# PSUM bank hand-over from the attention projection to the output projection in a two-layer hybrid transformer trunk

A Trainium2 kernel in raw Bass, reviewed for correctness before it was run.

## The reference

~~~python
import jax, jax.numpy as jnp
from jax import lax
import numpy as np
D_MODEL = 1024
BATCH = 1
SEQ = 256
DEPTH = 2
N_META = 16
N_HEADS = 16
N_KV_HEADS = 4
HEAD_DIM = 64
GQA_GROUP = N_HEADS // N_KV_HEADS
WINDOW = 128
BLOCK = 128
FRONT_PAD = (-N_META) % BLOCK
POOL_WINDOWS = (2, 4, 8, 16)
N_POOL_GROUPS = len(POOL_WINDOWS)
POOL_GROUP_DIM = D_MODEL // 8
POOL_DIM = N_POOL_GROUPS * POOL_GROUP_DIM
Q_DIM = N_HEADS * HEAD_DIM
KV_DIM = N_KV_HEADS * HEAD_DIM
IN_COLS = POOL_DIM + Q_DIM + 2 * KV_DIM + 2 * D_MODEL
SPLITS = [POOL_DIM, POOL_DIM + Q_DIM, POOL_DIM + Q_DIM + KV_DIM,
          POOL_DIM + Q_DIM + 2 * KV_DIM, POOL_DIM + Q_DIM + 2 * KV_DIM + D_MODEL]
D_FF = ((8 * D_MODEL // 3 + 127) // 128) * 128
RMS_EPS = 1e-6
NEG_INF = -1e30
FFN1_PRE, FFN1_POST, MIX_PRE, MIX_POST, FFN2_PRE, FFN2_POST = range(6)
kernel_name = "hybrid_pool_swa_gated_macaron"
def rmsnorm(x, g):
    xf = x.astype(jnp.float32)
    y = xf * lax.rsqrt(jnp.mean(xf * xf, axis=-1, keepdims=True) + RMS_EPS)
    return (y * g.astype(jnp.float32)).astype(x.dtype)
def swiglu(x, w_in, w_out):
    gate, up = jnp.split(x @ w_in, 2, axis=-1)
    return (jax.nn.silu(gate) * up) @ w_out
def alibi_slopes():
    m = 2.0 ** (-8.0 * np.arange(1, N_HEADS + 1) / N_HEADS)
    return jnp.asarray(m, dtype=jnp.float32).reshape(N_KV_HEADS, GQA_GROUP)
def pool_mixer(u, w_grp, scale, w_proj):
    B, L, _ = u.shape
    ug = u.reshape(B, L, N_POOL_GROUPS, POOL_GROUP_DIM)
    cs = jnp.cumsum(ug.astype(jnp.float32), axis=1)
    cs = jnp.pad(cs, ((0, 0), (1, 0), (0, 0), (0, 0)))
    t1 = jnp.arange(1, L + 1, dtype=jnp.int32)[:, None]
    win = jnp.asarray(POOL_WINDOWS, dtype=jnp.int32)[None, :]
    lag = jnp.maximum(t1 - win, 0)
    lagged = cs[:, lag, jnp.arange(N_POOL_GROUPS)[None, :], :]
    count = jnp.minimum(t1, win).astype(jnp.float32)
    pooled = (cs[:, 1:] - lagged) / count[None, :, :, None]
    mixed = (pooled - ug.astype(jnp.float32)).astype(u.dtype)
    mixed = jnp.einsum('blgc,gcd->blgd', mixed, w_grp).reshape(B, L, POOL_DIM) * scale
    return mixed @ w_proj
def swa_attention(q, k, v, sinks):
    B, L = q.shape[0], q.shape[1]
    Lp = L + FRONT_PAD
    nb = Lp // BLOCK
    padf = lambda a: jnp.pad(a, ((0, 0), (FRONT_PAD, 0), (0, 0), (0, 0)))
    qb = padf(q).reshape(B, nb, BLOCK, N_KV_HEADS, GQA_GROUP, HEAD_DIM)
    kb = padf(k).reshape(B, nb, BLOCK, N_KV_HEADS, HEAD_DIM)
    vb = padf(v).reshape(B, nb, BLOCK, N_KV_HEADS, HEAD_DIM)
    shift = lambda a: jnp.concatenate([jnp.zeros_like(a[:, :1]), a[:, :-1]], axis=1)
    kk = jnp.concatenate([shift(kb), kb], axis=2)
    vv = jnp.concatenate([shift(vb), vb], axis=2)
    k_meta, v_meta = k[:, :N_META], v[:, :N_META]
    scale = HEAD_DIM ** -0.5
    s_band = jnp.einsum('bnqkgd,bnskd->bnkgqs', qb, kk,
                        preferred_element_type=jnp.float32) * scale
    s_meta = jnp.einsum('bnqkgd,bmkd->bnkgqm', qb, k_meta,
                        preferred_element_type=jnp.float32) * scale
    q_pos = jnp.arange(Lp, dtype=jnp.int32).reshape(nb, BLOCK)
    k_pos = (jnp.arange(nb, dtype=jnp.int32)[:, None] - 1) * BLOCK + jnp.arange(2 * BLOCK, dtype=jnp.int32)[None, :]
    dist = q_pos[:, :, None] - k_pos[:, None, :]
    band_ok = (dist >= 0) & (dist < WINDOW) & (k_pos[:, None, :] >= FRONT_PAD)
    alibi_d = jnp.where(k_pos[:, None, :] >= FRONT_PAD + N_META, dist, 0).astype(jnp.float32)
    slopes = alibi_slopes()
    bias_band = jnp.where(band_ok[:, None, None],
                          -slopes[None, :, :, None, None] * alibi_d[:, None, None],
                          NEG_INF)
    s_band = s_band + bias_band[None]
    meta_pos = FRONT_PAD + jnp.arange(N_META, dtype=jnp.int32)
    meta_ok = (q_pos[:, :, None] - meta_pos[None, None, :]) >= WINDOW
    s_meta = jnp.where(meta_ok[None, :, None, None], s_meta, NEG_INF)
    sink = sinks.astype(jnp.float32).reshape(N_KV_HEADS, GQA_GROUP)[None, None, :, :, None, None]
    sink = jnp.broadcast_to(sink, s_band.shape[:-1] + (1,))
    logits = jnp.concatenate([s_band, s_meta, sink], axis=-1)
    probs = jax.nn.softmax(logits, axis=-1).astype(v.dtype)
    p_band = probs[..., :2 * BLOCK]
    p_meta = probs[..., 2 * BLOCK:2 * BLOCK + N_META]
    out = (jnp.einsum('bnkgqs,bnskd->bnqkgd', p_band, vv)
           + jnp.einsum('bnkgqm,bmkd->bnqkgd', p_meta, v_meta))
    return out.reshape(B, Lp, Q_DIM)[:, FRONT_PAD:]
def setup_inputs(seed: int = 0) -> dict:
    key = jax.random.key(seed)
    ks = jax.random.split(key, 13)
    nrm = lambda k, shape, fan_in: jax.random.normal(k, shape, jnp.float32) * (fan_in ** -0.5)
    x = jax.random.normal(ks[0], (BATCH, SEQ, D_MODEL), jnp.float32)
    meta_tokens = jax.random.normal(ks[1], (N_META, D_MODEL), jnp.float32)
    norm_g = 1.0 + 0.05 * jax.random.normal(ks[2], (DEPTH, 6, D_MODEL), jnp.float32)
    ffn_w_in = nrm(ks[3], (DEPTH, 2, D_MODEL, 2 * D_FF), D_MODEL)
    ffn_w_out = nrm(ks[4], (DEPTH, 2, D_FF, D_MODEL), D_FF)
    w_in = nrm(ks[5], (DEPTH, D_MODEL, IN_COLS), D_MODEL)
    pool_w_grp = nrm(ks[6], (DEPTH, N_POOL_GROUPS, POOL_GROUP_DIM, POOL_GROUP_DIM), POOL_GROUP_DIM)
    pool_scale = 1.0 + 0.05 * jax.random.normal(ks[7], (DEPTH, POOL_DIM), jnp.float32)
    w_pool_proj = nrm(ks[8], (DEPTH, POOL_DIM, D_MODEL), POOL_DIM)
    sinks = 0.5 * jax.random.normal(ks[9], (DEPTH, N_HEADS), jnp.float32)
    w_attn_proj = nrm(ks[10], (DEPTH, Q_DIM, D_MODEL), Q_DIM)
    w_o = nrm(ks[11], (DEPTH, D_MODEL, D_MODEL), D_MODEL)
    return {"x": x, "meta_tokens": meta_tokens, "norm_g": norm_g,
            "ffn_w_in": ffn_w_in, "ffn_w_out": ffn_w_out, "w_in": w_in,
            "pool_w_grp": pool_w_grp, "pool_scale": pool_scale,
            "w_pool_proj": w_pool_proj, "sinks": sinks,
            "w_attn_proj": w_attn_proj, "w_o": w_o}
def reference(x, meta_tokens, norm_g, ffn_w_in, ffn_w_out, w_in, pool_w_grp,
              pool_scale, w_pool_proj, sinks, w_attn_proj, w_o):
    B = x.shape[0]
    meta = jnp.broadcast_to(meta_tokens.astype(x.dtype)[None], (B, N_META, D_MODEL))
    h = jnp.concatenate([meta, x], axis=1)
    L = h.shape[1]
    for l in range(DEPTH):
        g = norm_g[l]
        h = h + 0.5 * rmsnorm(swiglu(rmsnorm(h, g[FFN1_PRE]), ffn_w_in[l, 0], ffn_w_out[l, 0]), g[FFN1_POST])
        hn = rmsnorm(h, g[MIX_PRE])
        u_pool, q, k, v, gate_pool, gate_attn = jnp.split(hn @ w_in[l], SPLITS, axis=-1)
        y_pool = pool_mixer(u_pool, pool_w_grp[l], pool_scale[l], w_pool_proj[l])
        attn = swa_attention(q.reshape(B, L, N_HEADS, HEAD_DIM),
                             k.reshape(B, L, N_KV_HEADS, HEAD_DIM),
                             v.reshape(B, L, N_KV_HEADS, HEAD_DIM), sinks[l])
        y_attn = attn @ w_attn_proj[l]
        merged = jax.nn.sigmoid(gate_pool) * y_pool + jax.nn.sigmoid(gate_attn) * y_attn
        h = h + rmsnorm(merged @ w_o[l], g[MIX_POST])
        h = h + 0.5 * rmsnorm(swiglu(rmsnorm(h, g[FFN2_PRE]), ffn_w_in[l, 1], ffn_w_out[l, 1]), g[FFN2_POST])
    return h[:, N_META:]
_drawn_inputs = setup_inputs
def setup_inputs(seed=0):
    import zlib
    import numpy as np
    out = dict(_drawn_inputs(seed))
    spreads = {}
    factors = {'sinks': 5.523}
    for name, (base, spread) in spreads.items():
        noise = np.random.default_rng([zlib.crc32(name.encode()), seed]).standard_normal(out[name].shape)
        drawn = base * np.exp(spread * noise) if base else spread * noise
        out[name] = __import__('jax').numpy.asarray(drawn.astype(out[name].dtype))
    for name, factor in factors.items():
        out[name] = (out[name] * factor).astype(out[name].dtype)
    return out
~~~

## The kernel before

This version failed with a data race:

~~~text
PsumBankConflict: PSUM bank conflict (core 0): PE WRITE(bank0) and the earlier DVE READ(bank0) both use PSUM bank 0, partitions 0-31, and nothing orders them: the earlier instruction is DVE instruction #356 and engine PE is only synchronized with DVE instructions through #355. Two engines may not access one 2048-byte PSUM bank within the same 32-partition quadrant at the same time, reads included and whether or not their bytes overlap (here partitions 0-127 on DVE and 0-127 on PE): the bank is one single-ported RAM per partition and the hardware does not arbitrate. On trn2 the NEFF runs to completion and NRT reports TRAINIUM_NC_ERROR_TYPE_PSUM_COLLISION (NRT_EXEC_COMPLETED_WITH_ERR, code 1004), a colliding read can return corrupted data and a colliding Activation or DVE write is mostly dropped; measured for every pairing of a PE write, an Activation read or write and a DVE read or write in one block, clean across quadrants and across banks. Order the two with a semaphore wait, or put them on different banks. (neuron-cc's scheduler fences such pairs, in a pass concourse does not run; Tile serializes the accesses to each PSUM bank.)
[cut]
~~~

Parts that the change does not touch are left out, as marked.

~~~python
from contextlib import ExitStack
import numpy as np
import concourse.bass as bass
from concourse import mybir
F32 = mybir.dt.float32
F32R = mybir.dt.float32r
ALU = mybir.AluOpType
ACT = mybir.ActivationFunctionType
AX_X = mybir.AxisListType.X
ds = bass.ds
P = 128
D = 1024
SEQ = 256
META = 16
T = META + SEQ
DEPTH = 2
HEADS, KV_HEADS, DH = 16, 4, 64
WINDOW = 128
POOL_WINDOWS = (2, 4, 8, 16)
GROUPS = len(POOL_WINDOWS)
POOL_DIM = GROUPS * P
Q_DIM = HEADS * DH
KV_DIM = KV_HEADS * DH
FF = ((8 * D // 3 + 127) // 128) * 128
EPS = 1e-6
KD = D // P
KF = FF // P
UW = 2 * P
RING = 4
OUT_K = (6, 5, 6, 5)
OUT_K0 = (0, 6, 11, 17)
B1, B2 = slice(META, META + P), slice(META + P, T)
BAND = T + META + P
FAR = 1e33
PAD = POOL_WINDOWS[-1]
U_FFN_IN = (0, 66)
U_FFN_OUT = (22, 88)
U_K, U_V, U_Q, U_POOL, U_GATE, U_PP, U_AP, U_WO = 38, 39, 40, 44, 46, 54, 58, 62
UNITS = 104
N_IN, N_OUT = FF * 2 // UW, 16
assert N_IN == 22 and sum(OUT_K) == KF and UNITS % RING == 0
T_FFN_IN, T_FFN_OUT = (0, 108), (44, 152)
T_KV, T_Q, T_POOL, T_GATE, T_PP, T_AP, T_WO = 52, 56, 64, 68, 84, 92, 100
TILES = 160
F_FFN_IN, F_FFN_OUT = (0, 54), (22, 76)
F_KV, F_Q, F_POOL, F_GATE, F_PP, F_AP, F_WO = 26, 28, 32, 34, 42, 46, 50
FINISHERS = 80
NORMS = 6
# ... lines 49 to 62 left out
def unit_dmas(u):
    return 2 if U_Q <= u < U_POOL else 4 if U_AP <= u < U_WO else 1
SLOT_DMAS = [sum(unit_dmas(u) for u in range(s, UNITS, RING)) for s in range(RING)]
def landed_at(u, layer, more=0):
    upto = sum(unit_dmas(v) for v in range(u % RING, u + 1, RING))
    return (layer * SLOT_DMAS[u % RING] + upto + more) * 16
def trunk(nc, x, meta_tokens, norm_g, ffn_w_in, ffn_w_out, w_in, pool_w_grp, pool_scale, w_pool_proj,
          sinks, w_attn_proj, w_o, geometry, out):
    with ExitStack() as ctx:
        def sb(name, shape, dt=F32):
            return ctx.enter_context(nc.sbuf_tensor(name, shape, dt))
        def sem(name):
            return ctx.enter_context(nc.semaphore(name))
# ... lines 76 to 78 left out
        h = sb("h", [P, KD, T])
        x_hi = sb("x_hi", [P, KD, T], F32R)
        x_lo = sb("x_lo", [P, KD, T], F32R)
        y = sb("y", [P, KD, T])
        sq = sb("sq", [P, 2, T])
# ... lines 84 to 132 left out
        bank = [ctx.enter_context(nc.psum_tensor(f"bank{b}", [P, 512], F32)) for b in range(8)]
        score_bank = (bank[2], bank[3])
        pT_bank, pTm_bank, o_bank, small = bank[4], bank[5], bank[6], bank[7]
        S_SUM, S_BC = 0, 128
# ... lines 137 to 170 left out
        biased = sem("biased")
        row_max = sem("row_max")
        neg_max = sem("neg_max")
        exp_done = sem("exp_done")
        den_ready = sem("den_ready")
        inv_ready = sem("inv_ready")
        p_ready = sem("p_ready")
        pT_done = sem("pT_done")
        pT_ready = sem("pT_ready")
        o_done = sem("o_done")
        ohi_ready = sem("ohi_ready")
        olo_ready = sem("olo_ready")
        tanh_done = sem("tanh_done")
        win_step = sem("win_step")
        win_done = sem("win_done")
        mixed_ready = sem("mixed_ready")
        grp_done = sem("grp_done")
        zhi_ready = sem("zhi_ready")
        zlo_ready = sem("zlo_ready")
        merged = sem("merged")
        final_T = sem("final_T")
        out_ready = sem("out_ready")
        def split_parts(u):
            s, n = u % RING, unit_k(u) * UW
            if not U_Q <= u < U_POOL:
                return [(raw[:, s, 0:n], w_hi[:, s, 0:n], w_lo[:, s, 0:n])]
            from_raw = raw[:, s, :].rearrange("p (k s t c) -> p t k s c", s=2, t=2, c=DH)
            to_hi, to_lo = (w[:, s, :].rearrange("p (k t s c) -> p t k s c", s=2, t=2, c=DH) for w in (w_hi, w_lo))
            return [(from_raw[:, t], to_hi[:, t], to_lo[:, t]) for t in range(2)]
        block = ctx.enter_context(nc.Block())
        WIN_STEPS = sum(g + 2 for g in range(GROUPS))
        @block.sync
        def _(sp):
            sp.dma_start(first_x, x[0].rearrange("(b p) d -> p b d", b=2)).then_inc(inputs_in, 16)
            sp.dma_start(first_meta, meta_tokens).then_inc(inputs_in, 16)
            sp.dma_start(first_rows[0:DEPTH * NORMS * KD, :], norm_g.rearrange("l n (k p) -> (l n k) p", p=P)
                         ).then_inc(inputs_in, 16)
            sp.dma_start(first_rows[DEPTH * NORMS * KD:n_rows, :], pool_scale.rearrange("l (g p) -> (l g) p", p=P)
                         ).then_inc(inputs_in, 16)
            sp.dma_start(geo[:, :], geometry).then_inc(inputs_in, 16)
            sp.dma_start(sink_all[:, :], sinks.rearrange("(o l) h -> o (l h)", o=1).to_broadcast([P, DEPTH * HEADS])
                         ).then_inc(inputs_in, 16)
            def slot_free(u, l, more=0):
                sp.wait_ge(lo_done, l * UNITS + u + 1 + more)
            def load(u, src, dst=None):
                s = u % RING
                to = raw[:, s, 0:unit_k(u) * UW].rearrange("p (k c) -> p k c", c=UW) if dst is None else dst
                sp.dma_start(to, src).then_inc(raw_landed[s], 16)
            def ffn_loads(l, f):
                w1 = ffn_w_in[ds(l, 1), f].rearrange("o (k p) n -> p (o k) n", p=P)
                w2 = ffn_w_out[ds(l, 1), f].rearrange("o (k p) n -> p (o k) n", p=P)
                u0 = U_FFN_IN[f]
                for j in range(2):
                    slot_free(u0 + j, l)
                    load(u0 + j, w1[:, :, j * FF:j * FF + UW])
                with sp.Fori(0, N_IN - 5, 4) as i:
                    for j in range(4):
                        slot_free(u0 + 2 + j, l, i)
                        load(u0 + 2 + j, w1[:, :, ds(i * (UW // 2) + (UW * (1 + j // 2) + j % 2 * FF), UW)])
                u0 = U_FFN_OUT[f]
                with sp.Fori(0, N_OUT - 3, 4) as i:
                    for j in range(4):
                        slot_free(u0 + j, l, i)
                        load(u0 + j, w2[:, OUT_K0[j]:OUT_K0[j] + OUT_K[j], ds(i * (UW // 4), UW)])
            with sp.Fori(0, DEPTH) as l:
                ffn_loads(l, 0)
                w = w_in[ds(l, 1)].rearrange("o (k p) n -> p (o k) n", p=P)
                q0, k0 = POOL_DIM, POOL_DIM + Q_DIM
                v0, g0 = k0 + KV_DIM, k0 + 2 * KV_DIM
                for u in range(U_K, U_PP):
                    slot_free(u, l)
                    if u == U_POOL:
                        sp.wait_ge(unit_done, l * UNITS + U_K + RING)
                        sp.dma_start(w_grp[:, :, :], pool_w_grp[ds(l, 1)].rearrange("o g c d -> c (o g) d")
                                     ).then_inc(w_grp_in, 16)
                    if U_Q <= u < U_POOL:
                        c = q0 + (8 * ((u - U_Q) // 2) + 2 * ((u - U_Q) % 2)) * DH
                        to = raw[:, u % RING, :].rearrange("p (k s c) -> p k s c", s=2, c=P)
                        for side in range(2):
                            load(u, w[:, :, c + side * 4 * DH:c + side * 4 * DH + P], to[:, :, side, :])
                    else:
                        c = (k0 if u == U_K else v0 if u == U_V else (u - U_POOL) * UW if u < U_GATE
                             else g0 + (u - U_GATE) * UW)
                        load(u, w[:, :, c:c + UW])
                wp = w_pool_proj[ds(l, 1)].rearrange("o (k p) n -> p (o k) n", p=P)
                for m in range(4):
                    slot_free(U_PP + m, l)
                    load(U_PP + m, wp[:, :, m * UW:(m + 1) * UW])
                wa = w_attn_proj[ds(l, 1)].rearrange("o (g s t f) n -> g s f (o t) n", g=2, s=2, t=4)
                for m in range(4):
                    u = U_AP + m
                    slot_free(u, l)
                    to = raw[:, u % RING, :].rearrange("p (g t c) -> p g t c", g=2, t=4)
                    for g in range(2):
                        for side in range(2):
                            load(u, wa[g, side, :, :, m * UW:(m + 1) * UW], to[side * DH:(side + 1) * DH, g])
                wo = w_o[ds(l, 1)].rearrange("o (k p) n -> p (o k) n", p=P)
                for m in range(4):
                    slot_free(U_WO + m, l)
                    load(U_WO + m, wo[:, :, m * UW:(m + 1) * UW])
                ffn_loads(l, 1)
            for b in range(2):
                sp.wait_ge(out_ready, 2 * b + 2)
                sp.dma_start(out[0, b * P:(b + 1) * P, :], out_sb[:, b, :]).then_inc(out_stored, 16)
            sp.wait_ge(out_stored, 32)
        @block.tensor
        def _(pe):
            pe.sem_inc(unit_done, RING)
            pe.sem_inc(ssq_done, 1)
            def weights(u, k, mt):
                s = u % RING
                return [w[:, s, k * UW + mt * P:k * UW + (mt + 1) * P] for w in (w_hi, w_lo)]
            def products(ps, w, a_hi, a_lo, start, stop):
                pe.matmul(ps[:, 0:T], w[0], a_hi, start=start, stop=False)
                pe.matmul(ps[:, 0:T], w[0], a_lo, start=False, stop=False)
                return pe.matmul(ps[:, 0:T], w[1], a_hi, start=False, stop=stop)
            def unit_split(u, l, more=0):
                pe.wait_ge(lo_done, l * UNITS + u + RING + 1 + more)
            def tile_free(t, l, lag, more=0):
                pe.wait_ge(tile_read, l * TILES + t - lag + 1 + more)
            def deep_pair(u, l, a_hi, a_lo, operand_ready, extra=None):
                unit_split(u, l)
                unit_split(u + 1, l)
                for k in range(KD):
                    operand_ready(k)
                    for c in range(4):
                        if k == KD - 1 and c == 2 and extra is not None:
                            extra()
                        last = products(bank[c], weights(u + c // 2, k, c % 2), a_hi[:, k, :], a_lo[:, k, :],
                                        k == 0, k == KD - 1)
                        if k == KD - 1:
                            last.then_inc(first_done if c % 2 == 0 else unit_done, 1)
            def unit_tile(u, l, mt, b, nk, a_hi, a_lo):
                for k in range(nk):
                    last = products(bank[b], weights(u, k, mt), a_hi[:, k, :], a_lo[:, k, :], k == 0, k == nk - 1)
                last.then_inc(first_done if mt == 0 else unit_done, 1)
            def unit(u, l, t, banks, lag, nk, a_hi, a_lo, more=0, more_t=0):
                unit_split(u, l, more)
                for mt in range(2):
                    tile_free(t + mt, l, lag, more_t)
                    unit_tile(u, l, mt, banks[mt], nk, a_hi, a_lo)
            def sum_squares(q, l):
                pe.wait_ge(acc_done, (l * NORMS + q + 1) * (KD - 2))
                pe.wait_ge(sq_done, (l * NORMS + q + 1) * KD)
                pe.wait_ge(r_ready, l * NORMS + q + 1)
                for b in range(3):
                    n = min(P, T - b * P)
                    o = small[0:n, S_SUM + b:S_SUM + b + 1]
                    pe.matmul(o, acc[:, b * P:b * P + n], ones[:, 0:1], start=True, stop=False)
                    last = pe.matmul(o, sq[:, 1, b * P:b * P + n], ones[:, 0:1], start=False, stop=True)
                last.then_inc(ssq_done, 1)
            def spread_rms(q, l):
                pe.wait_ge(rt_ready, l * NORMS + q + 1)
                for b in range(3):
                    n = min(P, T - b * P)
                    last = pe.matmul(small[:, S_BC + b * P:S_BC + b * P + n], rt[0:n, b:b + 1].to_broadcast([n, P]),
                                     ident[0:n, 0:n], start=True, stop=True)
                last.then_inc(bcast_done, 1)
            def x_tile(n, l):
                pe.wait_ge(xlo_ready, l * 4 * KD + n + 1)
            def ffn(f, l):
                u0, t0 = U_FFN_IN[f], T_FFN_IN[f]
                deep_pair(u0, l, x_hi, x_lo, lambda k: x_tile((0, 3 * KD)[f] + k, l), lambda: sum_squares(4 * f, l))
                spread_rms(4 * f, l)
                with pe.Fori(0, (N_IN - 2) // 4) as i:
                    for j in range(4):
                        b = 2 * (j % 2)
                        unit(u0 + 2 + j, l, t0 + 4 + 2 * j, (b, b + 1), 4, KD, x_hi, x_lo, i * 4, i * 8)
                u0, t0 = U_FFN_OUT[f], T_FFN_OUT[f]
                with pe.Fori(0, N_OUT // 4) as i:
                    for j in range(4):
                        unit_split(u0 + j, l, i * 4)
                        pe.wait_ge(hid_ready, l * 2 * KF + f * KF + OUT_K0[j] + OUT_K[j])
                        for mt in range(2):
                            if j == 0:
                                tile_free(t0 + mt, l, 2, i * 2)
                            for k in range(OUT_K[j]):
                                kk = OUT_K0[j] + k
                                last = products(bank[mt], weights(u0 + j, k, mt), hid_hi[:, kk, :], hid_lo[:, kk, :],
                                                kk == 0, kk == KF - 1)
                            if mt == 0 and j == 3:
                                last.then_inc(first_done, 1)
                        last.then_inc(unit_done, 1)
                sum_squares(4 * f + 1, l)
                spread_rms(4 * f + 1, l)
            def turn_v():
                for j in range(2):
                    for b, blk in enumerate((B1, B2)):
                        pe.transpose(pT_bank[:, b * KV_DIM + j * P:b * KV_DIM + (j + 1) * P], vT[:, j, blk], ident[:, :])
                for j in range(2):
                    last = pe.transpose(pTm_bank[:, j * P:(j + 1) * P], vT[:, j, 0:P], ident[:, :])
                last.then_inc(v_turned, 1)
            def rows(i):
                return slice((i % 2) * DH, (i % 2) * DH + DH)
            def scores0(l):
                for i in range(HEADS):
                    last = pe.matmul((o_bank, small)[i % 2][0:META, i // 2 * META:(i // 2 + 1) * META], qT[rows(i), i // 2, 0:META],
                                     kT[rows(i), i // 8, 0:META], start=True, stop=True)
                last.then_inc(s0_done, 1)
            def scores(i, l):
                if i >= 2:
                    pe.wait_ge(biased, l * HEADS + i - 1)
                sc = score_bank[i % 2]
                pe.matmul(sc[:, 0:T], qT[rows(i), i // 2, B2], kT[rows(i), i // 8, 0:T], start=True, stop=True)
                pe.matmul(sc[:, T:BAND], qT[rows(i), i // 2, B1], kT[rows(i), i // 8, 0:META + P], start=True,
                          stop=True).then_inc(score_done, 1)
            def turn_p(i, l):
                pe.wait_ge(p_ready, l * HEADS + i + 1)
                if i >= 1:
                    pe.wait_ge(pT_ready, l * HEADS + i)
                s = s_buf[:, i % 3, :]
                pe.transpose(pT_bank[:, 0:P], s[:, T + META:BAND], ident[:, :])
                pe.transpose(pT_bank[:, P:2 * P], s[:, META:META + P], ident[:, :])
                pe.transpose(pT_bank[:, 2 * P:3 * P], s[:, META + P:T], ident[:, :])
                pe.transpose(pTm_bank[:, 0:P], s[:, T:T + P], ident[:, :])
                pe.transpose(pTm_bank[:, P:2 * P], s[:, 0:P], ident[:, :]).then_inc(pT_done, 1)
            def attend(i, l):
                pe.wait_ge(pT_ready, l * HEADS + i + 1)
                if i == 0:
                    pe.wait_ge(v_ready, 2 * l + 2)
                    pe.wait_ge(s0_step, (l + 1) * S0_STEPS)
                if i % 2 == 0 and i >= 2:
                    pe.wait_ge(olo_ready, l * KD + i // 2)
                o = o_bank[rows(i), :]
                c = slice(kv_at(i) * DH, (kv_at(i) + 1) * DH)
                pe.matmul(o[:, 0:META], v_meta[0:META, c], p0T[0:META, i, 0:META], start=True, stop=False,
                          skip_group_check=True)
                pe.matmul(o[:, META:T], v_meta[0:META, c], pT_meta[0:META, i % 2, :], start=False, stop=False,
                          skip_group_check=True)
                pe.matmul(o[:, META:T], v_tok[:, 0, c], pT[:, i % 2, 0:2 * P], start=False, stop=False,
                          skip_group_check=True)
                pe.matmul(o[:, META + P:T], v_tok[:, 1, c], pT[:, i % 2, 2 * P:3 * P], start=False, stop=True,
                          skip_group_check=True).then_inc(o_done, 1)
            def group(g, l):
                pe.wait_ge(mixed_ready, l * GROUPS + g + 1)
                if g == 0:
                    pe.wait_ge(w_grp_in, l * 16 + 16)
                    pe.wait_ge(r_ready, l * NORMS + 4)
                else:
                    pe.wait_ge(zlo_ready, l * GROUPS + g)
                pe.matmul(small[:, S_BC:S_BC + T], w_grp[:, g, :], pool_u[:, g, PAD:], start=True, stop=True
                          ).then_inc(grp_done, 1)
            pe.wait_ge(inputs_in, 16 * 6)
            pe.wait_ge(consts, 1)
            pe.transpose(small[:, 0:n_rows], first_rows, ident[0:n_rows, 0:n_rows]).then_inc(first_T, 1)
            for k in range(KD):
                if k >= 4:
                    pe.wait_ge(h_ready, k - 3)
                b = bank[k % 4]
                pe.transpose(b[:, 0:META], first_meta[:, k * P:(k + 1) * P], ident[0:META, 0:META])
                pe.transpose(b[:, B1], first_x[:, 0, k * P:(k + 1) * P], ident[:, :])
                pe.transpose(b[:, B2], first_x[:, 1, k * P:(k + 1) * P], ident[:, :]).then_inc(first_T, 1)
            with pe.Fori(0, DEPTH) as l:
                ffn(0, l)
                deep_pair(U_K, l, x_hi, x_lo, lambda k: x_tile(KD + k, l), lambda: sum_squares(2, l))
                spread_rms(2, l)
                for n in range(4):
                    b = 2 * (n % 2)
                    unit(U_Q + n, l, T_Q + 2 * n, (b, b + 1), 4, KD, x_hi, x_lo)
                    if n == 1:
                        turn_v()
                unit(U_POOL, l, T_POOL, (0, 1), 2, KD, x_hi, x_lo)
                scores0(l)
                unit(U_POOL + 1, l, T_POOL + 2, (2, 3), 4, KD, x_hi, x_lo)
                for i in range(HEADS + 3):
                    if i < HEADS:
                        u, mt = U_GATE + i // 2, i % 2
                        if mt == 0:
                            unit_split(u, l)
                        tile_free(T_GATE + i, l, 2)
                        unit_tile(u, l, mt, mt, KD, x_hi, x_lo)
                        if i == 0:
                            pe.wait_ge(tile_read, l * TILES + T_GATE)
                        scores(i, l)
                    if 2 <= i < HEADS + 2:
                        turn_p(i - 2, l)
                    if i >= 3:
                        attend(i - 3, l)
                    if i in GROUP_STEPS:
                        group(GROUP_STEPS.index(i), l)
                    if i >= HEADS:
                        m = i - HEADS
                        if m == 0:
                            pe.wait_ge(zlo_ready, (l + 1) * GROUPS)
                            pe.wait_ge(biased, (l + 1) * HEADS)
                        unit(U_PP + m, l, T_PP + 2 * m, (2 * (m % 2), 2 * (m % 2) + 1), 2 if m == 0 else 4,
                             GROUPS, z_hi, z_lo)
                unit(U_PP + 3, l, T_PP + 6, (2, 3), 4, GROUPS, z_hi, z_lo)
                pe.wait_ge(olo_ready, (l + 1) * KD)
                for m in range(4):
                    b = 2 * (m % 2)
                    unit(U_AP + m, l, T_AP + 2 * m, (b, b + 1), 4, KD, o_hi, o_lo)
                deep_pair(U_WO, l, x_hi, x_lo, lambda k: x_tile(2 * KD + k, l))
                for m in range(2, 4):
                    b = 2 * (m % 2)
                    unit(U_WO + m, l, T_WO + 2 * m, (b, b + 1), 4, KD, x_hi, x_lo)
                sum_squares(3, l)
                spread_rms(3, l)
                ffn(1, l)
            pe.wait_ge(h_ready, KD * (3 * DEPTH + 1))
            for b in range(2):
                for half_d in range(2):
                    for k in range(4):
                        last = pe.transpose(bank[2 * b + half_d][:, k * P:(k + 1) * P],
                                            h[:, 4 * half_d + k, (B1, B2)[b]], ident[:, :])
                    last.then_inc(final_T, 1)
        @block.scalar
        def _(act):
            act.sem_inc(silu_done, 2)
            def split_hi(u, l, more=0):
                act.wait_ge(raw_landed[u % RING], landed_at(u, l, more))
                act.wait_ge(unit_done, l * UNITS + u + 1 + (more * 4))
                for w, hi, _ in split_parts(u):
                    last = act.activation(hi, w, ACT.Copy)
                last.then_inc(hi_done, 1)
            def square(q, l, m, src, ready, at):
                act.wait_ge(ready, at)
                if m < 2:
                    act.wait_ge(ssq_done, l * NORMS + q + 1)
                else:
                    act.wait_ge(acc_done, (l * NORMS + q) * (KD - 2) + max(1, m - 2))
                act.activation(sq[:, m % 2, :], src, ACT.Square).then_inc(sq_done, 1)
            def pre_norm(n, l):
                if n == 0:
                    act.wait_ge(layer_consts, l + 1)
                for k in range(KD):
                    act.wait_ge(h_ready, l * 3 * KD + n * KD + k + 1)
                    act.activation(x_hi[:, k, :], h[:, k, :], ACT.Copy,
                                   scale=g_cur[:, 2 * n * KD + k:2 * n * KD + k + 1]).then_inc(xhi_ready, 1)
                    square(2 * n, l, k, h[:, k, :], h_ready, l * 3 * KD + n * KD + k + 1)
            def silus(f, l, pair, more=0):
                for j in range(2):
                    act.wait_ge(tile_read, l * TILES + T_FFN_IN[f] + 4 * pair + j + 1 + more * 4)
                    act.wait_ge(hf_ready, l * 2 * KF + f * KF + 2 * pair + j + 1 + more * 2)
                    act.activation(silu[:, j, :], gate_r[:, j, :], ACT.Silu).then_inc(silu_done, 1)
            def ffn(f, l):
                u0 = U_FFN_IN[f]
                split_hi(u0 + 3, l)
                silus(f, l, 0)
                split_hi(u0 + 4, l)
                with act.Fori(0, 4) as i:
                    for j in range(4):
                        split_hi(u0 + 5 + j, l, i)
                        if j % 2 == 1:
                            silus(f, l, 1 + j // 2, i * 2)
                for j in range(18, 22):
                    split_hi(u0 + j + 3, l)
                    if j % 2 == 1:
                        silus(f, l, (j - 1) // 2)
                u0 = U_FFN_OUT[f]
                for i in range(4):
                    for j in range(4):
                        if u0 + 3 + 4 * i + j < UNITS:
                            split_hi(u0 + 3 + 4 * i + j, l)
                    for m in (2 * i, 2 * i + 1):
                        square(4 * f + 1, l, m, y[:, m, :], tile_read, l * TILES + T_FFN_OUT[f] + m + 1)
            def exps(i, l):
                act.wait_ge(neg_max, l * HEADS + i + 1)
                s, st = s_buf[:, i % 3, :], stats[:, i % 3, :]
                act.activation(s[:, 0:T], s[:, 0:T], ACT.Exp, bias=st[:, 2:3], accum_out=st[:, 4:5])
                act.activation(s[:, T:BAND], s[:, T:BAND], ACT.Exp, bias=st[:, 3:4], accum_out=st[:, 5:6])
                act.activation(st[:, 6:8], st[:, 2:4], ACT.Exp, bias=sink_cur[:, i:i + 1]).then_inc(exp_done, 1)
            def take_pT(i, l):
                act.wait_ge(pT_done, l * HEADS + i + 1)
                if i >= 2:
                    act.wait_ge(o_done, l * HEADS + i - 1)
                act.activation(pT[:, i % 2, :], pT_bank[:, 0:3 * P], ACT.Copy)
                act.activation(pT_meta[0:META, i % 2, :], pTm_bank[0:META, 0:2 * P], ACT.Copy).then_inc(pT_ready, 1)
            def tanh(m, l):
                act.wait_ge(tile_read, l * TILES + T_GATE + m + 1)
                act.activation(gates[:, m, :], gates[:, m, :], ACT.Tanh, scale=0.5).then_inc(tanh_done, 1)
            def merge_hi(m, l):
                act.wait_ge(merged, l * KD + m + 1)
                act.activation(x_hi[:, m, :], gates[:, m, :], ACT.Copy, scale=0.5).then_inc(xhi_ready, 1)
            with act.Fori(0, DEPTH) as l:
                for u in range(3):
                    split_hi(u, l)
                pre_norm(0, l)
                ffn(0, l)
                pre_norm(1, l)
                act.preload_act_table(ACT.Exp)
                for u in range(41, 45):
                    split_hi(u, l)
                act.wait_ge(v_turned, l + 1)
                act.activation(v_tok[:, :, :], pT_bank[:, :].rearrange("p (b c) -> p b c", b=2), ACT.Copy
                               ).then_inc(v_ready, 1)
                act.activation(v_meta[:, :], pTm_bank[0:META, 0:KV_DIM], ACT.Copy).then_inc(v_ready, 1)
                for u in range(45, 49):
                    split_hi(u, l)
                for i in range(HEADS + 3):
                    if i == 0:
                        act.wait_ge(s0_step, l * S0_STEPS + S0_SHIFTED)
                        act.activation(s0[0:META, :, 0:META], s0[0:META, :, 0:META], ACT.Exp)
                        act.activation(stats0[:, 2, :], stats0[:, 1, :], ACT.Exp).then_inc(s0_exp, 1)
                    if 1 <= i <= HEADS:
                        tanh(i - 1, l)
                    if i < HEADS:
                        exps(i, l)
                    if i % 2 == 0 and i < HEADS:
                        split_hi(49 + i // 2, l)
                    if i >= HEADS:
                        split_hi(57 + i - HEADS, l)
                    if 2 <= i < HEADS + 2:
                        take_pT(i - 2, l)
                split_hi(60, l)
                for n in range(4):
                    split_hi(61 + n, l)
                    if n >= 1:
                        merge_hi(2 * n - 2, l)
                        merge_hi(2 * n - 1, l)
                merge_hi(6, l)
                merge_hi(7, l)
                act.preload_act_table(ACT.Silu)
                split_hi(65, l)
                split_hi(66, l)
                for m in range(4):
                    square(3, l, m, y[:, m, :], tile_read, l * TILES + T_WO + m + 1)
                split_hi(67, l)
                for m in range(4, 6):
                    square(3, l, m, y[:, m, :], tile_read, l * TILES + T_WO + m + 1)
                split_hi(68, l)
                for m in range(6, 8):
                    square(3, l, m, y[:, m, :], tile_read, l * TILES + T_WO + m + 1)
                pre_norm(2, l)
                ffn(1, l)
        @block.vector
        def _(dve):
# ... lines 598 to 637 left out
            def x_low(n, l, k):
                at = (0, KD, 3 * KD)[n]
                dve.wait_ge(xhi_ready, l * 4 * KD + at + k + 1)
                dve.scalar_tensor_tensor(out=x_lo[:, k, :], in0=h[:, k, :],
                                         scalar=g_cur[:, 2 * n * KD + k:2 * n * KD + k + 1],
                                         in1=x_hi[:, k, :].bitcast(F32), op0=ALU.mult, op1=ALU.subtract
                                         ).then_inc(xlo_ready, 1)
            def boundary(n, l):
# ... lines 646 to 649 left out
                for k in range(KD):
                    add_update(n, l, k)
                    if n < 2 and k >= 1:
                        x_low(n + 1, l, k - 1)
                if n < 2:
# ... lines 655 to 693 left out
            def take_q(n, l):
                b = 2 * (n % 2)
                take(U_Q + n, F_Q + n, l, (b, b + 1), lambda j, ps: dve.scalar_tensor_tensor(
                    out=qT[:, 2 * n + j, :], in0=ps, scalar=DH ** -0.5, in1=r[:, :], op0=ALU.mult, op1=ALU.mult))
            def take_pool(n, l):
                take(U_POOL + n, F_POOL + n, l, (2 * n, 2 * n + 1), lambda j, ps: dve.tensor_tensor(
                    pool_u[:, 2 * n + j, PAD:], ps, r[:, :], ALU.mult))
            def take_gate_tile(m, l):
# ... lines 702 to 761 left out
            def take_z(g, l):
                dve.wait_ge(grp_done, l * GROUPS + g + 1)
                ps = small[:, S_BC:S_BC + T]
                dve.tensor_scalar(z_hi[:, g, :], ps, scale_cur[:, g:g + 1], None, ALU.mult).then_inc(zhi_ready, 1)
                dve.wait_ge(zhi_ready, l * GROUPS + g + 1)
                dve.scalar_tensor_tensor(out=z_lo[:, g, :], in0=ps, scalar=scale_cur[:, g:g + 1],
# ... lines 768 to 776 left out
            def merge_lo(m, l):
                dve.wait_ge(xhi_ready, l * 4 * KD + 2 * KD + m + 1)
                dve.scalar_tensor_tensor(out=x_lo[:, m, :], in0=gates[:, m, :], scalar=0.5,
                                         in1=x_hi[:, m, :].bitcast(F32), op0=ALU.mult, op1=ALU.subtract
                                         ).then_inc(xlo_ready, 1)
            dve.wait_ge(first_T, 1)
# ... lines 783 to 787 left out
            with dve.Fori(0, DEPTH) as l:
# ... lines 789 to 798 left out
                rms_in(2, l)
                take(U_K, F_KV, l, (0, 1), lambda j, ps: dve.tensor_tensor(kT[:, j, :], ps, r[:, :], ALU.mult))
                take(U_V, F_KV + 1, l, (2, 3), lambda j, ps: dve.tensor_tensor(vT[:, j, :], ps, r[:, :], ALU.mult))
                split_lo(42, l)
                split_lo(43, l)
# ... lines 804 to 810 left out
                for i in range(HEADS + 4):
# ... lines 812 to 815 left out
                    if i < HEADS:
                        take_gate_tile(i, l)
                    if i % 2 == 0 and i < HEADS:
                        split_lo(49 + i // 2, l)
                    if i == 0:
                        softmax0_end(l)
                    if HEADS <= i < HEADS + 3:
                        split_lo(57 + i - HEADS, l)
                        if i > HEADS:
                            n = i - HEADS - 1
                            gated(0, n, U_PP + n, F_PP + n, l)
                    if i >= 5 and i % 2 == 1:
                        take_o((i - 5) // 2, l)
                    if i in MIX_STEPS:
# ... lines 830 to 844 left out
                def take_y(n):
                    b = 2 * (n % 2)
                    take(U_WO + n, F_WO + n, l, (b, b + 1), lambda j, ps: dve.tensor_copy(y[:, 2 * n + j, :], ps))
                take_y(0)
                take_y(1)
# ... lines 850 to 944 left out
WINDOW_STEPS = (0, 2, 4, 6)
MIX_STEPS = (1, 3, 5, 7)
GROUP_STEPS = (3, 5, 7, 9)
S0_STEPS, S0_SHIFTED = 10, 5
def geometry_table():
    keys = np.arange(T)
    parts = []
    for first, n_keys in ((META + P, T), (META, META + P)):
        d = (first + np.arange(P))[:, None] - keys[None, :n_keys]
        parts.append(np.where(keys[None, :n_keys] < META, 0.0, np.where((d >= 0) & (d < WINDOW), d, FAR)))
    k = np.arange(META)
    mask = np.where(k[None, :] <= (np.arange(P)[:, None] % META), 0.0, -1e30)
    parts.append(np.tile(mask, (1, HEADS)))
    t = np.arange(PAD) + 1
    parts.append(np.tile(np.concatenate([w / np.minimum(t, w) for w in POOL_WINDOWS])[None], (P, 1)))
    return np.concatenate(parts, axis=1).astype(np.float32)
_INS = ["x", "meta_tokens", "norm_g", "ffn_w_in", "ffn_w_out", "w_in", "pool_w_grp", "pool_scale",
        "w_pool_proj", "sinks", "w_attn_proj", "w_o"]
def kernel(**inputs):
# ... lines 964 to 967 left out
    for name in _INS + ["geometry"]:
        a = geometry_table() if name == "geometry" else np.ascontiguousarray(inputs[name])
        arrays[f"in_{name}"] = a
        args.append(nc.dram_tensor(f"in_{name}", a.shape, F32, kind="ExternalInput").ap())
    args.append(nc.dram_tensor("out_h", (1, SEQ, D), F32, kind="ExternalOutput").ap())
# ... lines 973 to 976 left out
~~~

## The change

The output projection `w_o` runs its first two weight units through `deep_pair`, which keeps four PSUM banks open and consumes each merged activation tile as soon as it is split. The change gives `deep_pair` an optional first-tile index `t`. With it, the tensor engine waits, before the first write into each of the four banks, until the vector engine has read the tile that last used that bank. Only the `w_o` call passes `t`, because the other calls are already ordered.

~~~diff
--- before.py
+++ after.py
@@ -287,14 +287,16 @@
             def unit_split(u, l, more=0):
                 pe.wait_ge(lo_done, l * UNITS + u + RING + 1 + more)
             def tile_free(t, l, lag, more=0):
                 pe.wait_ge(tile_read, l * TILES + t - lag + 1 + more)
-            def deep_pair(u, l, a_hi, a_lo, operand_ready, extra=None):
+            def deep_pair(u, l, a_hi, a_lo, operand_ready, extra=None, t=None):
                 unit_split(u, l)
                 unit_split(u + 1, l)
                 for k in range(KD):
                     operand_ready(k)
                     for c in range(4):
+                        if k == 0 and t is not None:
+                            tile_free(t + c, l, 4)
                         if k == KD - 1 and c == 2 and extra is not None:
                             extra()
                         last = products(bank[c], weights(u + c // 2, k, c % 2), a_hi[:, k, :], a_lo[:, k, :],
                                         k == 0, k == KD - 1)
@@ -459,9 +461,9 @@
                 pe.wait_ge(olo_ready, (l + 1) * KD)
                 for m in range(4):
                     b = 2 * (m % 2)
                     unit(U_AP + m, l, T_AP + 2 * m, (b, b + 1), 4, KD, o_hi, o_lo)
-                deep_pair(U_WO, l, x_hi, x_lo, lambda k: x_tile(2 * KD + k, l))
+                deep_pair(U_WO, l, x_hi, x_lo, lambda k: x_tile(2 * KD + k, l), t=T_WO)
                 for m in range(2, 4):
                     b = 2 * (m % 2)
                     unit(U_WO + m, l, T_WO + 2 * m, (b, b + 1), 4, KD, x_hi, x_lo)
                 sum_squares(3, l)
~~~

## The check

The check is the build for the chip, then a run in the instruction-level simulator with its race detector on. The run must end, and the outputs must be finite and agree with the reference within bounds. The ways it can end:

A. it passes
B. a data race: two accesses to the same memory (SBUF, PSUM or DRAM) that nothing orders, a PSUM bank conflict among them
C. a semaphore race: a wait that different increments can meet, or an increment or clear that is not ordered with a wait and can change what the wait sees
D. deadlock or hang: instructions wait on each other for ever, whether the build finds the cycle, the simulator stops, or the run times out
E. NaN or inf turns up in an output or on the way
F. wrong values: finite, but they differ from the reference by more than the check allows
G. a read of memory that was never written or still holds another tile's data, or an access out of bounds
H. the build refuses the kernel: no space, an operand or instruction that the hardware rules do not allow, or a check of the builder such as low-precision accumulation
I. the chip stops the program with an error

## The review, before the run

**The conflict being closed.** The AP units (attention projection) write tiles 92 to 99: m=0 in banks 0,1; m=1 in banks 2,3; m=2 (tiles 96, 97) in banks 0,1; m=3 (tiles 98, 99) in banks 2,3. The old `deep_pair(U_WO, ...)` started bank 0 after two kinds of wait:
- `unit_split` up to unit 63, which waits for `split_lo(63)`;
- `x_tile(2 * KD)`, which needs only `merge_lo(0)`, hence only AP tile 92.

Neither covers the read of tile 96. "Synchronized through #355, earlier read #356" fits `split_lo(63)` followed directly by the first read in `gated(1, 2)`. The Trainium skill's PSUM page says two engines on one bank and quadrant collide unless ordered, reads included.

**Arithmetic of the new wait.** `tile_free(t + c, l, 4)` waits for `tile_read >= l*160 + 97 + c`.
- c=0 needs 97, so tile 96 (bank 0) is read; c=1 needs 98, tile 97 (bank 1).
- c=2 needs 99, tile 98 (bank 2); c=3 needs 100, tile 99 (bank 3).

Each value names the bank's last occupant. The wait sits before the `start=True` product at k=0, and later k add to the same open banks. The `l * TILES` base is right in layer 1.

**Deadlock.** PE now holds at k=0, c=2 and c=3 until `gated(1, 3)` has read its tiles.
- All AP matmuls are issued before `deep_pair`.
- `split_hi(64)` needs unit 60 done, and unit 64's load needs `split_lo(60)`; neither needs a WO product.
- ACT reaches `split_hi(65)` and `split_hi(66)` only after `merge_hi(7)`, which needs the last gated tile. So DVE must read tiles 98 and 99 before those splits.
- `split_hi(66)` needs unit 62, the first WO unit, but comes after the reads PE waits for. No cycle.

**Other `deep_pair` calls, without `t`.**
- FFN1, layer 0: `x_low(0, ...)` runs in the layer loop, after the initial h copies on DVE. Safe.
- K/V: `x_low(1, ...)` follows the norm over all y tiles, so tiles 50, 51 and earlier are read. Safe.
- FFN2: `x_tile(3 * KD + k)` comes after all `take_y`. Safe.
- FFN1, layer 1: follows the last h update. Safe.

**Other bank users.**
- Gates use lag 2 on banks 0,1; tile 70 waits for tile 68. Scores on banks 2,3 wait for `tile_read >= T_GATE`.
- PP m=1 on banks 2,3 follows `biased` for all heads. AP m=2 waits for tile 92, and WO m=2 for tile 100.
- `small`: group waits cover s0 and the r read; `zlo_ready` for all groups is waited on before `sum_squares(3)`.
- The final transposes wait for `h_ready` of 56, behind every earlier bank read.

**Counts.** `first_done` per layer: 22+4+2+4+2+8+4+4+4+22+4 = 80, equal to `FINISHERS`. `unit_done` is 104. The change adds no increment. `tile_read` is used as in `unit`.

**Buffers.** `merge_hi` and `merge_lo` rewrite x_hi and x_lo only after AP products, when PE has finished the gate units. Squares for norm 3 reuse `sq` under `acc_done` counts 1, 1, 2, 3, 4, 5; the last square stays in `sq[:, 1]`, which `sum_squares` reads.

**Numerics and shapes.** The products, splits and masks are untouched. In `attend`, the first `start=True` clears the bits of its own two quadrants, and later columns overwrite and then accumulate. The geometry table matches the reference band, with zero bias on meta keys.

**Least trust.** The omitted DVE lines around `gated`, `merge_lo` and what follows `take_y(1)` deserve the least trust. If `tile_read` were raised before a tile's last PSUM read, the new wait would be short. The old run may also have stopped here, leaving the WO tail, FFN2 and layer 1 unseen. The visible lag waits rely on the same meaning of `tile_read`, and FFN2 repeats FFN1's schedule.

Chances: A 81%, B 8%, C 2%, D 4%, E 1%, F 3%, G 0.5%, H 0.3%, I 0.2%.

Forecast: A.

## The result

The version passed the check.

## Why

**What decides.** The earlier version stopped on a PSUM bank conflict: "PE WRITE(bank0) and the earlier DVE READ(bank0)". The only differences now are the optional argument `t`, the wait under `if k == 0 and t is not None`, and `t=T_WO` at one call. The version with them passes, so the missing order lay at the `U_WO` call.

**Why the old order was short.** The last AP tile in bank 0 is tile 96 (`T_AP` = 92, m=2, banks 0,1). Before writing bank 0 again, the old `deep_pair` waited for two things (the AP unit with m=3, issued before it, had waited for the reads of tiles 94 and 95). `unit_split` covers DVE up to the split of unit 63. `x_tile(2 * KD)` covers DVE up to the first `merge_lo`. The report says PE was "only synchronized with DVE instructions through #355", while the read was #356, so these waits reached one instruction too little.

**Why the new order is enough.** `tile_free(t + c, l, 4)` waits for `tile_read` of at least `l * TILES` + 97 + c.
- c=0 needs 97, so tile 96 (bank 0) has been read.
- c=1 needs 98, so tile 97 (bank 1) has been read.
- c=2 needs 99, so tile 98 (bank 2) has been read.
- c=3 needs 100, so tile 99 (bank 3) has been read.

Each wait stands before the `start` product of its bank. Later k only add to banks already owned. The base `l * TILES` keeps layer 1 right.

**Why it does not deadlock.** PE issues all AP units before `deep_pair`, so tiles 96 to 99 are already on their way. On ACT, the merges up to `merge_hi(7, l)` come before `split_hi(66, l)`, the first split that needs a finished WO unit (`unit_done` of 67 + 104·l, which is unit 62). The reads PE waits for therefore need no WO product.

**Other `deep_pair` calls.** They pass no `t`. Their `x_tile` waits follow `x_low`. For K/V and FFN2, `x_low` sits in `boundary` after `add_update`. Before these calls PE has also passed `sum_squares`, whose squares wait for `tile_read` of every y tile, so the old banks have been read. In the first and second layer's FFN1, the operand should follow a complete h, though the DVE lines that would show it are not printed. The clean run agrees.

**Small slips that would break it (not run).**
- Lag 5 makes c=0 wait for 96, so only tile 95 is known to be read. The bank 0 conflict returns.
- Dropping `l * TILES` makes the wait already true in layer 1, and the conflict returns there.
- With lag 2, PE stops at k=0, c=2 for a count of 101, the read of tile 100. That tile is this pair's own bank 0 result, finished only at `k == KD - 1`, later in the same PE code. PE would wait for DVE's read, and DVE for PE's product.
- A wait at `k == KD - 1` instead of `k == 0` would come after the first write.

**What is not settled.** The DVE code for `gated` is not printed, so it is an inference that #356 reads tile 96. The same holds for the point at which `tile_read` rises; the pass supports a rise at or after the last read. No run drops the waits for c=1, 2 or 3 one by one. From the code each closes a bank that nothing visible orders, but the report named bank 0 only.

## On a chip

The bank hand-over rests on semaphore counts in the code, not on timing, so it should carry over to a chip. The margin of the numbers on hardware stays open: the Trainium skill's "ScalarE: Activation LUTs" reports `exp` off by up to 165 ULP, and nothing shown says whether the simulator reproduces that or the float32r products exactly.

## The review in hindsight

The forecast was right. The deciding step was to list the AP tiles by bank and set the new count beside them: "c=0 needs 97, so tile 96 (bank 0) is read", and so on to c=3. It then asked whether PE could now wait on itself, and closed that with the ACT order, where `split_hi(66)` is the first split to need a finished WO unit and stands after `merge_hi(7)`. It also went through the `deep_pair` calls that pass no `t`, which matters because the report as printed names one pair, and other pairs could have been open too.

One step is looser than it reads. "`x_tile(2 * KD)`, which needs only `merge_lo(0)`, hence only AP tile 92" counts just the data need. The tool's phrase "synchronized with DVE instructions through #355" fits the rule that a wait on DVE, when the increment it counts sits on a compute instruction as in `merge_lo`, covers every earlier DVE compute instruction too, so what `x_tile` covers depends on where `merge_lo(0)` stands in DVE order. The conclusion is unharmed, since the failed run shows the cover ended before the bank 0 read.

## What to carry to other kernels

When a matmul group opens several PSUM banks at once, list the last tile in each bank and check that a wait before the first write covers the read of that tile. Waits for operands need not do this: here they ended one DVE instruction short, and the run failed. After adding such a wait, check that the awaited reads need nothing the waiting engine issues later. The Trainium skill's "PSUM — Partial Sum Buffer" says to guard by bank and quadrant, not by address.
